# A change to a kernel

A Trainium2 kernel in Tile. Each change is traced through the code before it is run; then its result is given, and at the end why.

## The inputs

From the reference program:

~~~python
D_MODEL = 1024
BATCH = 1
SEQ = 2048
DEPTH = 1
N_MIXERS = 3
EPS = 1e-6
CONV_WIDTH = 3
E_CONV = 2 * D_MODEL
HEAD_DIM = 64
ATT_HEADS = D_MODEL // HEAD_DIM
E_ATT = ATT_HEADS * HEAD_DIM
DILATION_PATTERNS = ((128, 1), (512, 4), (2048, 16))
N_DIL_GROUPS = len(DILATION_PATTERNS)
ATT_BLOCK = 128
REL_BUCKETS = 32
REL_MAX_DIST = 2048
NEG_INF = -1e30
E_SSM = D_MODEL
SSM_GROUP = 16
SSM_GROUPS = E_SSM // SSM_GROUP
SSM_STATE = 64
DT_MIN = 0.001
DT_MAX = 0.1
kernel_name = 'hybrid_conv_dilattn_s5_adaln_trunk'
_drawn_inputs = setup_inputs
def setup_inputs(seed: int = 0) -> dict:
    key = jax.random.key(seed)
    ks = iter(jax.random.split(key, 64))
    def nrm(shape, scale):
        return jax.random.normal(next(ks), shape, jnp.float32) * scale
    D = D_MODEL
    inp = {}
    inp['x'] = nrm((BATCH, SEQ, D), 1.0)
    inp['c'] = nrm((BATCH, D), 1.0)
    inp['rel_bias'] = nrm((REL_BUCKETS, N_DIL_GROUPS * ATT_HEADS), 0.1)
    inp['final_g'] = 1.0 + nrm((D,), 0.01)
    def ada(prefix):
        inp[prefix + 'ada_w'] = nrm((D, 3 * D), 0.5 * D ** -0.5)
        inp[prefix + 'ada_b'] = nrm((3 * D,), 0.01)
    def conv_layer(prefix):
        ada(prefix)
        inp[prefix + 'w_in'] = nrm((D, 4 * E_CONV), D ** -0.5)
        inp[prefix + 'conv_w'] = nrm((CONV_WIDTH, E_CONV), CONV_WIDTH ** -0.5)
        inp[prefix + 'conv_b'] = nrm((E_CONV,), 0.01)
        inp[prefix + 'w_out'] = nrm((E_CONV, D), E_CONV ** -0.5)
    conv_layer('l0_')
    ada('l1_')
    inp['l1_w_in'] = nrm((D, (3 * N_DIL_GROUPS + 1) * E_ATT), D ** -0.5)
    inp['l1_w_out'] = nrm((E_ATT, D), E_ATT ** -0.5)
    ada('l2_')
    inp['l2_w_in'] = nrm((D, 2 * E_SSM), D ** -0.5)
    inp['l2_log_dt'] = jax.random.uniform(next(ks), (SSM_GROUPS,), jnp.float32, math.log(DT_MIN), math.log(DT_MAX))
    inp['l2_lambda_re'] = -0.5 + nrm((SSM_GROUPS, SSM_STATE), 0.01)
    inp['l2_lambda_im'] = math.pi * jnp.arange(SSM_STATE, dtype=jnp.float32)[None, :] + nrm((SSM_GROUPS, SSM_STATE), 0.01)
    inp['l2_b_re'] = nrm((SSM_GROUPS, SSM_STATE, SSM_GROUP), (2 * SSM_GROUP) ** -0.5)
    inp['l2_b_im'] = nrm((SSM_GROUPS, SSM_STATE, SSM_GROUP), (2 * SSM_GROUP) ** -0.5)
    inp['l2_c_re'] = nrm((SSM_GROUPS, SSM_GROUP, SSM_STATE), SSM_STATE ** -0.5)
    inp['l2_c_im'] = nrm((SSM_GROUPS, SSM_GROUP, SSM_STATE), SSM_STATE ** -0.5)
    inp['l2_d_skip'] = nrm((E_SSM,), 1.0)
    inp['l2_w_glu'] = nrm((E_SSM, E_SSM), E_SSM ** -0.5)
    inp['l2_b_glu'] = nrm((E_SSM,), 0.01)
    inp['l2_w_out'] = nrm((E_SSM, D), E_SSM ** -0.5)
    conv_layer('l3_')
    return inp
def setup_inputs(seed=0):
    import zlib
    import numpy as np
    out = dict(_drawn_inputs(seed))
    spreads = {}
    factors = {'final_g': 35.599, 'l0_ada_b': 5.339, 'l0_conv_b': 26.422}
    for name, (base, spread) in spreads.items():
        noise = np.random.default_rng([zlib.crc32(name.encode()), seed]).standard_normal(out[name].shape)
        drawn = base * np.exp(spread * noise) if base else spread * noise
        out[name] = jnp.asarray(drawn.astype(out[name].dtype))
    for name, factor in factors.items():
        out[name] = (out[name] * factor).astype(out[name].dtype)
    return out
~~~

## The kernel

This version passes the check below. Lines that stand in the diff are not repeated here, as marked.

~~~python
from contextlib import ExitStack
import concourse.bass as bass
import concourse.tile as tile
from concourse import mybir
from concourse.masks import make_identity
from concourse._compat import with_exitstack
F32 = mybir.dt.float32
F32R = mybir.dt.float32r
AF = mybir.ActivationFunctionType
ALU = mybir.AluOpType
P = 128
EPS = 1e-6
@with_exitstack
def trunk_kernel(ctx: ExitStack, tc: tile.TileContext, x, c, final_g, ada_w, ada_b,
                 w_in, conv_w, conv_b, w_out, out):
    nc = tc.nc
    S, D = x.shape
# ... lines 18 to 50 stand in the diff
    nc.scalar.activation(sc, c_sb, AF.Silu)
    ident = const.tile([P, P], F32, name="ident")
    make_identity(nc, ident)
    ones = const.tile([P, P], F32, name="ones")
    nc.vector.memset(ones, 1.0)
    ones_r = const.tile([P, P], F32R, name="ones_r")
    nc.vector.tensor_copy(ones_r, ones)
    nhalf = const.tile([P, 1], F32, name="nhalf")
    nc.vector.memset(nhalf, -0.5)
    tails = const.tile([P, NJ, CW - 1], F32, name="tails")
    nc.vector.memset(tails, 0.0)
    scale1 = const.tile([P, KD], F32, name="scale1")
# ... lines 63 to 74 stand in the diff
        nc.gpsimd.tensor_scalar(ms, ss[:, 0:1], ss[:, 1:2], EPS, ALU.add, ALU.add)
        rs = small.tile([P, 1], F32, name="rs", tag="rs")
        nc.gpsimd.tensor_tensor(rs, ms, nhalf, ALU.pow)
# ... lines 78 to 193 stand in the diff
            nc.tensor.transpose(ps[:, j * (CW + 1):(j + 1) * (CW + 1)], rs[j // KD][:CW + 1, i * P:(i + 1) * P],
# ... lines 195 to 474 stand in the diff
    nc = _bacc.Bacc("TRN2", target_bir_lowering=False, num_devices=1)
    args = [nc.dram_tensor(f"in_{n}_dram", shapes[n], F32, kind="ExternalInput").ap() for n in _INS]
    args[0] = args[0].rearrange("b s d -> (b s) d")
    o = nc.dram_tensor("out_0_dram", shapes['x'], F32, kind="ExternalOutput").ap()
    with tile.TileContext(nc) as tc:
        trunk_kernel(tc, *args, o.rearrange("b s d -> (b s) d"))
    return nc
def kernel(**inputs):
    import numpy as _np
    from concourse.bass_utils import run_bass_kernel_spmd as _run
    arrays = {n: _np.ascontiguousarray(inputs[n]) for n in _INS}
    nc = build({n: a.shape for n, a in arrays.items()})
    r = _run(nc, [{f"in_{n}_dram": a for n, a in arrays.items()}], core_ids=[0])
    return r.results[0]["out_0_dram"]
~~~

## The check

Each version is built for the chip and then run in the instruction-level simulator with its race detector on. The run must end, and the outputs must be finite and agree with the reference within bounds. A version can fail by a data race, a semaphore race, a deadlock, NaN or inf, wrong values, a read of memory that it has not written, or a refusal by the build. The simulator fills memory that was never written with NaN and refuses most reads of bytes that still belong to an earlier tile. Tile gives a tile its slot at its first write; tiles of one tag take their slots in the order in which the code first writes them, while other ready work may be reordered; a deadlock over slots is found when the kernel is built.

## Change 1, to the kernel above

~~~diff
--- before.py
+++ after.py
@@ -18,33 +18,31 @@
     E = w_out.shape[0]
     CW = conv_w.shape[0]
     KD = D // P
+    KH = KD // 2
     NJ = E // P
     CH = 512
     NH = 2
     SH = S // NH
-    NC = SH // CH
-    NT = SH // P
     ST = CH // P
+    NG = 2 * NJ
     U, GC, GB, Z = range(4)
-    QS = (Z, U, GC, GB)
     const = ctx.enter_context(tc.tile_pool(name="const", bufs=1))
-    hpool = ctx.enter_context(tc.tile_pool(name="hpool", bufs=NC * KD))
-    accp = ctx.enter_context(tc.tile_pool(name="accp", bufs=NT))
-    wpool = ctx.enter_context(tc.tile_pool(name="wpool", bufs=5))
+    opp = ctx.enter_context(tc.tile_pool(name="opp", bufs=32))
+    wp = ctx.enter_context(tc.tile_pool(name="wp", bufs=6))
     rawp = ctx.enter_context(tc.tile_pool(name="rawp", bufs=4))
-    wop = ctx.enter_context(tc.tile_pool(name="wop", bufs=2))
-    yp = ctx.enter_context(tc.tile_pool(name="yp", bufs=2))
-    elp = ctx.enter_context(tc.tile_pool(name="elp", bufs=8))
+    sp = ctx.enter_context(tc.tile_pool(name="sp", bufs=4))
+    elp = ctx.enter_context(tc.tile_pool(name="elp", bufs=11))
     small = ctx.enter_context(tc.tile_pool(name="small", bufs=4))
     psum = ctx.enter_context(tc.tile_pool(name="psum", bufs=8, space=bass.MemoryType.PSUM))
+    dram = ctx.enter_context(tc.tile_pool(name="dram", bufs=1, space=bass.MemoryType.DRAM))
     def bank():
         return psum.tile([P, 512], F32, name="ps", tag="ps")
     def raw(name="raw"):
         return rawp.tile([P, D], F32, name=name, tag="raw")
     def el(name):
         return elp.tile([P, CH + CW - 1], F32, name=name, tag="el")
-    def acc_slot(name):
-        return accp.tile([P, D], F32, name=name, tag="acc")
+    def op(name, dt=F32R):
+        return opp.tile([P, 2, CH], dt, name=name, tag="op")
     c_sb = const.tile([P, KD], F32, name="c_sb")
     nc.sync.dma_start(c_sb, c.rearrange("b (p r) -> (b p) r", p=P))
     sc = const.tile([P, KD], F32, name="sc")
@@ -63,12 +61,14 @@
     shift = const.tile([P, KD], F32, name="shift")
     gate = const.tile([P, D], F32, name="gate")
     cpar = const.tile([P, NJ, CW + 1], F32, name="cpar")
+    y_d = dram.tile([NJ, P, S], F32, name="y_d")
+    h_d = dram.tile([2, KD, P, CH], F32, name="h_d")
+    op_d = dram.tile([7, KH, P, 2, CH], F32, name="op_d")
     def warm_up(ps, a, n):
         for _ in range(n):
             nc.tensor.matmul(ps[:, :a.shape[1]], lhsT=a[:, :P], rhs=a, start=True, stop=True)
     def square_sum(ss, src, h):
-        cols = slice(h * 512, (h + 1) * 512)
-        nc.scalar.activation(el("sq")[:, :512], src[:, cols], AF.Square, scale=float(D) ** -0.5,
+        nc.scalar.activation(el("sq")[:, :512], src, AF.Square, scale=float(D) ** -0.5,
                              accum_out=ss[:, h:h + 1])
     def rstd(ss):
         ms = small.tile([P, 1], F32, name="ms", tag="ms")
@@ -78,116 +78,85 @@
         return rs
     def sums():
         return small.tile([P, 2], F32, name="ss", tag="ss")
-    def token_rows(hf, t):
-        return slice(hf * SH + t * P, hf * SH + (t + 1) * P)
-    def load_x(hf, ci, slot):
+    def load_x(ci):
         xs = []
         for t in range(ci * ST, (ci + 1) * ST):
-            a = slot("xn")
-            nc.sync.dma_start(a, x[token_rows(hf, t), :])
+            a = op("xn", F32)
+            nc.sync.dma_start(a.rearrange("p h n -> p (h n)"), x[t * P:(t + 1) * P, :])
             xs.append(a)
         return xs
-    def norm_x(xs, on_vector):
-        for i, a in enumerate(xs):
-            ss = sums()
-            for h in range(2):
-                square_sum(ss, a, h)
-            rs = rstd(ss)
-            if i < on_vector:
-                nc.vector.tensor_scalar_mul(a, a, rs)
-            else:
-                nc.scalar.activation(a, a, AF.Copy, scale=rs)
-    def turn_x(xns, k, ts=range(ST), tp=None):
-        tp = bank() if tp is None else tp
-        for t in ts:
-            nc.tensor.transpose(tp[:, t * P:(t + 1) * P], xns[t][:, k * P:(k + 1) * P], ident)
+    def norm_x(a):
+        ss = sums()
+        for h in range(2):
+            square_sum(ss, a[:, h], h)
+        nc.vector.tensor_scalar_mul(a, a, rstd(ss))
+    def turn_x(xns, k):
+        tp = bank()
+        for t, a in enumerate(xns):
+            nc.tensor.transpose(tp[:, t * P:(t + 1) * P], a[:, k // KH, k % KH * P:(k % KH + 1) * P], ident)
         return tp
-    def make_h(tp, k, on_scalar=False, sub=nc.gpsimd.tensor_sub):
-        h = el("h")[:, :CH]
-        hh = hpool.tile([P, CH], F32R, name="hh", tag="hh")
-        hl = hpool.tile([P, CH], F32R, name="hl", tag="hl")
-        for a in (hh, h) if on_scalar else (h,):
-            nc.scalar.activation(a, tp, AF.Identity, bias=shift[:, k:k + 1], scale=scale1[:, k:k + 1])
-        if not on_scalar:
-            nc.vector.tensor_copy(hh, h)
-        sub(hl, h, hh.bitcast(F32))
-        return hh, hl
-    def make_hs(xns, ks, subs=(nc.gpsimd.tensor_sub,)):
-        return [make_h(turn_x(xns, k), k, sub=subs[k % len(subs)]) for k in ks]
+    def make_h(a, tp, k):
+        nc.scalar.activation(a, tp, AF.Identity, bias=shift[:, k:k + 1], scale=scale1[:, k:k + 1])
+    def split(src, hi, lo, eng):
+        nc.scalar.copy(hi, src)
+        eng.tensor_sub(lo, src, hi.bitcast(F32))
+    def split_op(src, eng=nc.vector):
+        t = op("b")
+        split(src, t[:, 0], t[:, 1], eng)
+        return t
     ada_v = ada_w.rearrange("(p r) (t n) -> p r t n", p=P, t=3)
-    ada_n = [0]
-    def ada_slot():
-        ada_n[0] += 1
-        return yp.tile([P, 1024], F32, name="ada", tag=("yh", "yl")[ada_n[0] % 2])
-    MK = KD // 2
-    def mod_start(cols, t0, nt, tag):
-        m = wop.tile([P, nt, cols.stop - cols.start], F32, name="mod", tag=tag)
+    MC = 2 * P
+    AR = 2
+    def mod_start(k):
+        m = sp.tile([P, 2, MC], F32, name="mod", tag="sp")
         nc.vector.memset(m, 0.0)
-        nc.sync.dma_start(m[0:1], ada_b.rearrange("(o t n) -> o t n", o=1, t=3)[:, t0:t0 + nt, cols])
+        nc.sync.dma_start(m[0:1], ada_b.rearrange("(o t n) -> o t n", o=1, t=3)[:, 0:2, k * P:k * P + MC])
         return m
-    R = 1024 // (2 * P)
     def load_ada(k):
         tiles = []
-        for r0 in range(0, KD, R):
-            a = ada_slot().rearrange("p (r t n) -> p r t n", r=R, t=2)
+        for r in range(0, KD, AR):
+            a = op("ada", F32).rearrange("p r (t n) -> p r t n", t=2)
             for t in range(2):
-                nc.sync.dma_start(a[:, :, t, :], ada_v[:, r0:r0 + R, t, k * P:(k + 1) * P])
+                nc.sync.dma_start(a[:, :, t, :], ada_v[:, r:r + AR, t, k * P:k * P + MC])
             tiles.append(a)
-        return [tiles[r // R][:, r % R] for r in range(KD)]
-    def mod_cols(mods, k):
-        return mods[k // MK][:, :, k % MK * P:(k % MK + 1) * P]
-    def mod_sum(m, ada):
-        for r, a in enumerate(ada):
-            nc.vector.scalar_tensor_tensor(m, a, sc[:, r:r + 1], m, ALU.mult, ALU.add)
+        return tiles
+    def mod_sum(m, tiles):
+        for i, a in enumerate(tiles):
+            for r in range(AR):
+                nc.vector.scalar_tensor_tensor(m, a[:, r], sc[:, i * AR + r:i * AR + r + 1], m, ALU.mult, ALU.add)
     def mod_turn(m, k):
         ps = bank()
         for t in range(2):
-            nc.tensor.matmul(ps[:, t:t + 1], lhsT=m[:, t], rhs=ones[:, 0:1], start=True, stop=True)
-        mod_done(ps, k)
-    def mod_done(ps, k):
+            nc.tensor.matmul(ps[:, t:t + 1], lhsT=m[:, t, k % 2 * P:(k % 2 + 1) * P], rhs=ones[:, 0:1],
+                             start=True, stop=True)
         nc.scalar.copy(shift[:, k:k + 1], ps[:, 0:1])
         nc.scalar.add(scale1[:, k:k + 1], ps[:, 1:2], 1.0)
-    def mod_product(m, ada, rows):
-        ps = bank()
-        row = ps[0:1, 0:2 * P].rearrange("p (t n) -> p t n", t=2)
-        todo = [(sc[:, r:r + 1], ada[r]) for r in rows] + [(ones[:, 0:1], m)]
-        for n, (a, b) in enumerate(todo):
-            nc.tensor.matmul(row, lhsT=a, rhs=b, start=n == 0, stop=n == len(todo) - 1)
-        return row
-    def mod_product_turn(row, k):
-        sb = el("row")[0:1, 0:2 * P]
-        nc.scalar.copy(sb.rearrange("p (t n) -> p t n", t=2), row)
-        ps = bank()
-        for t in range(2):
-            nc.tensor.transpose(ps[:, t:t + 1], sb[:, t * P:(t + 1) * P], ident[0:1, 0:1])
-        mod_done(ps, k)
-    def gate_sum(m, rows):
-        for r in rows:
-            a = raw()
+    def make_gate():
+        m = op("gate_m", F32).rearrange("p h n -> p (h n)")
+        nc.vector.memset(m, 0.0)
+        nc.sync.dma_start(m[0:1], ada_b.rearrange("(o t n) -> o t n", o=1, t=3)[:, 2, :])
+        for r in range(KD):
+            a = op("ada_g", F32).rearrange("p h n -> p (h n)")
             nc.sync.dma_start(a, ada_v[:, r, 2, :])
             nc.vector.scalar_tensor_tensor(m, a, sc[:, r:r + 1], m, ALU.mult, ALU.add)
-    def gate_parts(m):
-        hi = wop.tile([P, D], F32R, name="m_hi", tag="wo_hi")
-        lo = wop.tile([P, D], F32R, name="m_lo", tag="wo_lo")
-        nc.scalar.copy(hi, m)
-        nc.gpsimd.tensor_sub(lo, m, hi.bitcast(F32))
-        return hi, lo
-    def spread_gate(parts):
+            yield
+        parts = [op("m_part").rearrange("p h n -> p (h n)") for _ in range(2)]
+        split(m, *parts, nc.vector)
+        yield
         for h in range(2):
             ps = bank()
             for n, a in enumerate(parts):
                 nc.tensor.matmul(ps, lhsT=ones_r, rhs=a[:, h * 512:(h + 1) * 512], start=n == 0, stop=n == 1)
             nc.scalar.copy(gate[:, h * 512:(h + 1) * 512], ps)
-    def load_conv():
+            yield
+    def make_conv():
         rs = []
         for h in range(E // D):
-            r = acc_slot("conv")
+            r = raw("conv")
             cols = slice(h * D, (h + 1) * D)
             nc.sync.dma_start(r[0:CW, :], conv_w[:, cols])
             nc.sync.dma_start(r[CW:CW + 1, :], conv_b[cols].unsqueeze(0))
             rs.append(r)
-        return rs
-    def turn_conv(rs):
         ps = bank()
         for j in range(NJ):
             i = j % KD
@@ -195,280 +164,365 @@
                                 ident[:CW + 1, :CW + 1])
         nc.vector.tensor_copy(cpar.rearrange("p j w -> p (j w)"), ps[:, :NJ * (CW + 1)])
     w_view = w_in.rearrange("(k p) (q j n) -> p k q j n", p=P, q=4, j=NJ)
-    def split(src, hi, lo, eng):
-        nc.scalar.copy(hi, src)
-        eng.tensor_sub(lo, src, hi.bitcast(F32))
-    class KWeights:
-        def __init__(self, j, qs, pool, tags):
-            self.j, self.qs = j, qs
-            self.n = len(qs) * P
-            self.raw = raw()[:, :2 * self.n]
-            self.parts = [pool.tile([P, 2 * self.n], F32R, name="w", tag=tag) for tag in tags]
-        def cols(self, k):
-            return slice(k % 2 * self.n, (k % 2 + 1) * self.n)
-        def load(self, k):
-            qs = self.qs
-            nc.sync.dma_start(self.raw[:, self.cols(k)].rearrange("p (q n) -> p q n", q=len(qs)),
-                              w_view[:, k, qs.start:qs.stop:qs.step, self.j, :])
-        def split(self, k, eng):
-            cols = self.cols(k)
-            split(self.raw[:, cols], *[t[:, cols] for t in self.parts], eng)
-        def at(self, k, q):
-            i = k % 2 * len(self.qs) + self.qs.index(q)
-            return [t[:, i * P:(i + 1) * P] for t in self.parts]
-    w_todo = []
-    w_ready = {}
-    def w_ahead(n=1):
-        for _ in range(min(n, len(w_todo))):
-            j, q = w_todo.pop(0)
-            r = raw()
-            nc.sync.dma_start(r.rearrange("p (k n) -> p k n", k=KD), w_view[:, :, q, j, :])
-            w_ready[j, q] = [wpool.tile([P, KD * P], F32R, name=tag, tag=tag) for tag in ("w_hi", "w_lo")]
-            split(r, *w_ready[j, q], nc.vector)
-    def w_by_q(j, q):
-        while (j, q) not in w_ready:
-            w_ahead()
-        parts = w_ready[j, q]
-        def at(k):
-            return [t[:, k * P:(k + 1) * P] for t in parts]
-        return at
-    def load_wo(j):
-        r = raw()
-        nc.sync.dma_start(r, w_out[j * P:(j + 1) * P, :])
-        nc.vector.tensor_mul(r, r, gate)
-        hi = wop.tile([P, D], F32R, name="wo_hi", tag="wo_hi")
-        lo = wop.tile([P, D], F32R, name="wo_lo", tag="wo_lo")
-        nc.scalar.copy(hi, r)
-        nc.gpsimd.tensor_sub(lo, r, hi.bitcast(F32))
-        return hi, lo
-    def mm_in(banks, w, hs, k):
-        hi, lo = w
-        for a, i in ((lo, 0), (hi, 0), (hi, 1)):
-            for ps, h in zip(banks, hs):
-                nc.tensor.matmul(ps, lhsT=a, rhs=h[k][i], start=(k == 0 and a is lo),
-                                 stop=(k == KD - 1 and i == 1))
+    OPERAND = {1: "A11", 2: "A12", 3: "S4", 4: "A22", 5: "S1", 6: "S2", 7: "S3"}
+    def rows(g):
+        return [(q, g // 2) for q in ((GC, GB) if g % 2 else (Z, U))]
+    class Weights:
+        def __init__(self, g, n=2):
+            self.a = []
+            for q, j in rows(g)[:n]:
+                r = raw()
+                nc.sync.dma_start(r.rearrange("p (k n) -> p k n", k=KD), w_view[:, :, q, j, :])
+                self.a.append([r[:, h * CH:(h + 1) * CH] for h in range(2)])
+            self.s = {}
+        def sum(self, name):
+            if name[0] == "A":
+                return self.a[int(name[1]) - 1][int(name[2]) - 1]
+            if name in self.s:
+                return self.s[name]
+            (a11, a12), (a21, a22) = self.a
+            if name == "S1":
+                d = sp.tile([P, CH], F32, name="s1", tag="sp")
+                nc.gpsimd.tensor_add(d, a21, a22)
+            elif name == "S2":
+                s1 = self.sum("S1")
+                d = sp.tile([P, CH], F32, name="s2", tag="sp")
+                nc.gpsimd.tensor_sub(d, s1, a11)
+            elif name == "S3":
+                d = a21
+                nc.gpsimd.tensor_sub(d, a11, a21)
+            else:
+                d = self.sum("S2")
+                nc.gpsimd.tensor_sub(d, a12, d)
+            self.s[name] = d
+            return d
+        def operand(self, p):
+            t = wp.tile([P, 2, CH], F32R, name="w", tag="w")
+            split(self.sum(OPERAND[p]), t[:, 0], t[:, 1], nc.vector)
+            return t
     PASSES = ((1, 0), (0, 0), (0, 1))
-    def mm_in_k(banks, ws, h, k, passes=PASSES):
-        for part, i in passes:
-            for ps, w in zip(banks, ws):
-                nc.tensor.matmul(ps, lhsT=w[part], rhs=h[k][i], start=(k == 0 and part == 1),
-                                 stop=(k == KD - 1 and i == 1))
+    def product(ps, w, b, first, last):
+        for k in range(KH):
+            for n, (i, m) in enumerate(PASSES):
+                nc.tensor.matmul(ps, lhsT=w[:, i, k * P:(k + 1) * P], rhs=b[k][:, m],
+                                 start=first and k == 0 and n == 0, stop=k == KH - 1 and n == 2,
+                                 skip_group_check=True)
     class Mixer:
-        def __init__(self, j):
-            self.j = j
-            self.sz, self.v, self.t = {}, {}, {}
-            self.yh = None
-        def take(self, q, ci, ps):
+        def __init__(self, hf, j):
+            self.hf, self.j = hf, j
+            self.sz, self.v, self.gc, self.gb = {}, {}, {}, {}
+        def finish(self):
             j = self.j
-            if q == Z:
-                self.sz[ci] = el("sz")[:, :CH]
-                nc.scalar.activation(self.sz[ci], ps, AF.Silu)
-            elif q == U:
-                self.v[ci] = el("v")
-                nc.scalar.copy(self.v[ci][:, 2:], ps)
-            elif q == GC:
+            for ci in range(2):
                 v = self.v[ci]
-                nc.vector.tensor_mul(v[:, 2:], ps, v[:, 2:])
-                nc.gpsimd.tensor_copy(v[:, 0:2], tails[:, j, :])
-                nc.gpsimd.tensor_copy(tails[:, j, :], v[:, CH:CH + 2])
+                left = tails[:, j, :] if ci == 0 else self.v[0][:, CH:CH + 2]
+                nc.gpsimd.tensor_copy(v[:, 0:2], left)
                 t = el("t")[:, :CH]
                 nc.scalar.activation(t, v[:, 2:], AF.Identity, bias=cpar[:, j, 3:4], scale=cpar[:, j, 2:3])
                 for w in (1, 0):
                     nc.vector.scalar_tensor_tensor(t, v[:, w:CH + w], cpar[:, j, w:w + 1], t, ALU.mult, ALU.add)
                 nc.gpsimd.tensor_mul(t, t, self.sz[ci])
-                self.t[ci] = t
+                nc.vector.tensor_mul(t, t, self.gb[ci])
+                r0 = self.hf * SH + ci * CH
+                nc.sync.dma_start(y_d[j, :, r0:r0 + CH], t)
+                yield
+            nc.gpsimd.tensor_copy(tails[:, j, :], self.v[1][:, CH:CH + 2])
+    mixers = {}
+    def mixer(hf, g):
+        if (hf, g // 2) not in mixers:
+            mixers[hf, g // 2] = Mixer(hf, g // 2)
+        return mixers[hf, g // 2]
+    class Pair:
+        def __init__(self, hf, g):
+            self.g, self.mx = g, mixer(hf, g)
+            self.ps = {}
+        def target(self, p):
+            name = {1: "A", 2: "A", 6: "B", 7: "D", 4: "D", 5: "C", 3: "C"}[p]
+            first = name not in self.ps
+            if first:
+                self.ps[name] = bank()
+            return self.ps[name], first
+        def run(self, p, w, bops):
+            ps, first = self.target(p)
+            product(ps, w, bops[p], first, True)
+            self.take(p, ps)
+        def keep_p1(self, a, eng=None):
+            self.u = a
+            (eng or nc.scalar.copy)(a, self.ps["A"])
+        def take_c11(self, a=None):
+            mx, ps = self.mx, self.ps["A"]
+            if self.g % 2 == 0:
+                mx.sz[0] = el("sz")[:, :CH] if a is None else a
+                nc.scalar.activation(mx.sz[0], ps, AF.Silu)
+            elif a is not None:
+                mx.gc[0] = a
+                nc.scalar.copy(a, ps)
             else:
-                t = self.t[ci]
-                cols = slice(ci * CH, (ci + 1) * CH)
-                if self.yh is None:
-                    self.yh = yp.tile([P, SH], F32R, name="yh", tag="yh")
-                    self.yl = yp.tile([P, SH], F32R, name="yl", tag="yl")
-                nc.vector.tensor_mul(t, ps, t)
-                nc.scalar.copy(self.yh[:, cols], t)
-                nc.gpsimd.tensor_sub(self.yl[:, cols], t, self.yh[:, cols].bitcast(F32))
-    def mm_out(parts, t, h, acc):
-        ps = bank()
-        cols = slice(h * 512, (h + 1) * 512)
-        rows = slice(t * P, (t + 1) * P)
-        todo = [(a, b) for mx, (hi, lo) in parts for a, b in ((mx.yl, hi), (mx.yh, hi), (mx.yh, lo))]
-        for n, (a, b) in enumerate(todo):
-            nc.tensor.matmul(ps, lhsT=a[:, rows], rhs=b[:, cols], start=n == 0, stop=n == len(todo) - 1)
-        nc.vector.tensor_add(acc[t][:, cols], acc[t][:, cols], ps)
-    def group(j, q, cis, hs):
-        w = w_by_q(j, q)
-        w_ahead()
-        banks = [bank() for _ in cis]
-        for k in range(KD):
-            mm_in(banks, w(k), [hs[ci] for ci in cis], k)
-        return list(zip(cis, banks))
-    def load_acc(hf):
-        return [a for ci in range(NC) for a in load_x(hf, ci, acc_slot)]
-    def finish(hf, t, acc, rs, fg):
+                nc.vector.tensor_mul(mx.v[0][:, 2:], ps, mx.v[0][:, 2:])
+        def take(self, p, ps):
+            mx, b = self.mx, self.g % 2
+            if p == 1:
+                self.keep_p1(el("u")[:, :CH])
+            elif p == 6:
+                nc.vector.tensor_add(self.u, ps, self.u)
+            elif p == 7:
+                t = el("gb" if b else "v")
+                if b:
+                    self.c22 = mx.gb[1] = t[:, :CH]
+                else:
+                    mx.v[1] = t
+                    self.c22 = t[:, 2:]
+                nc.vector.tensor_add(self.c22, ps, self.u)
+            elif p == 5:
+                nc.vector.tensor_add(self.c22, ps, self.c22)
+            elif p == 2:
+                self.take_c11()
+            elif p == 4:
+                t = el("gb" if b else "v")
+                if b:
+                    c21 = mx.gb[0] = t[:, :CH]
+                else:
+                    mx.v[0] = t
+                    c21 = t[:, 2:]
+                nc.vector.tensor_add(c21, ps, self.u)
+            else:
+                nc.vector.tensor_add(self.u, ps, self.u)
+                if b == 0:
+                    mx.sz[1] = self.u
+                    nc.scalar.activation(self.u, self.u, AF.Silu)
+                else:
+                    if 0 in mx.gc:
+                        nc.vector.tensor_mul(mx.v[0][:, 2:], mx.gc[0], mx.v[0][:, 2:])
+                    nc.vector.tensor_mul(mx.v[1][:, 2:], self.u, mx.v[1][:, 2:])
+    ORDER = (1, 6, 7, 5, 2, 4, 3)
+    EU = 3
+    early = [Pair(0, g) for g in list(range(0, 2 * EU, 2)) + list(range(1, 2 * EU, 2))]
+    for pr in early:
+        pr.target(1)
+    warm_up(early[-1].ps["A"], ones, 28)
+    x0 = load_x(0)
+    mods = [mod_start(k) for k in range(0, KD, 2)]
+    def load_early(k):
+        r = raw()[:, :2 * EU * P]
+        for i, q in enumerate((Z, GC)):
+            nc.sync.dma_start(r[:, i * EU * P:(i + 1) * EU * P].rearrange("p (j n) -> p j n", j=EU),
+                              w_view[:, k, q, 0:EU, :])
+        return r
+    def split_early(r):
+        hi, lo = [wp.tile([P, 2 * EU * P], F32R, name="we", tag="w") for _ in range(2)]
+        split(r, hi, lo, nc.gpsimd)
+        return hi, lo
+    ada = load_ada(0)
+    we = {k: load_early(k) for k in range(2)}
+    for a in x0:
+        norm_x(a)
+    h0 = {}
+    bops = {1: [], 2: []}
+    def half_block(n):
+        ts = [op("hr", F32) for _ in range(2)]
+        return [ts[k // 2][:, k % 2] for k in range(KH)]
+    b11, b21 = half_block("b11"), half_block("b21")
+    for k in range(KD):
+        if k % 2 == 0:
+            mod_sum(mods[k // 2], ada)
+            if k + 2 < KD:
+                ada = load_ada(k + 2)
+                for i in (k + 2, k + 3):
+                    we[i] = load_early(i)
+        mod_turn(mods[k // 2], k)
+        tp = turn_x(x0, k)
+        h = (b11 + b21)[k]
+        make_h(h, tp, k)
+        t = op("b")
+        make_h(t[:, 0], tp, k)
+        nc.vector.tensor_sub(t[:, 1], h, t[:, 0].bitcast(F32))
+        bops[1 if k < KH else 2].append(t)
+        w = split_early(we.pop(k))
+        for n, (i, m) in enumerate(PASSES):
+            for e, pr in enumerate(early):
+                nc.tensor.matmul(pr.ps["A"], lhsT=w[i][:, e * P:(e + 1) * P], rhs=t[:, m],
+                                 start=k == 0 and n == 0, stop=k % KH == KH - 1 and n == 2, skip_group_check=True)
+        if k == KH - 1:
+            keep = [op("keep", F32) for _ in range(2)]
+            for e, pr in enumerate(early):
+                a = keep[e // 2][:, e % 2] if e < 4 else el("u")[:, :CH]
+                pr.keep_p1(a, nc.scalar.copy if e % 2 else nc.vector.tensor_copy)
+    x1 = load_x(1)
+    keep = [op("keep", F32) for _ in range(2)]
+    for e, pr in enumerate(early):
+        pr.take_c11(None if e < EU else keep[(e - EU) // 2][:, (e - EU) % 2])
+    for a in x1:
+        norm_x(a)
+    b12, b22 = half_block("b12"), half_block("b22")
+    for k in range(KD):
+        make_h((b12 + b22)[k], turn_x(x1, k), k)
+    make_conv()
+    both = (nc.vector, nc.gpsimd)
+    def sums_of(k, b11, b12, b21, b22, t2):
+        nc.vector.tensor_sub(b11, b12, b11)
+        nc.vector.tensor_sub(t2, b22, b11)
+    t2 = [sp.tile([P, CH], F32, name="t2", tag="sp") for _ in range(KH)]
+    for k in range(KH):
+        nc.vector.tensor_sub(b11[k], b12[k], b11[k])
+        nc.vector.tensor_sub(t2[k], b22[k], b11[k])
+    bops[6] = [split_op(t2[k], both[k % 2]) for k in range(KH)]
+    for k in range(KH):
+        both[k % 2].tensor_sub(b12[k], b22[k], b12[k])
+    bops[7] = [split_op(b12[k], both[k % 2]) for k in range(KH)]
+    bops[5] = [split_op(b11[k], both[k % 2]) for k in range(KH)]
+    for k in range(KH):
+        both[k % 2].tensor_sub(b21[k], b21[k], t2[k])
+    bops[4] = [split_op(b21[k], both[k % 2]) for k in range(KH)]
+    bops[3] = [split_op(b22[k], both[k % 2]) for k in range(KH)]
+    def make_second():
+        for ci in range(2):
+            xs = load_x(2 + ci)
+            yield
+            for a in xs:
+                norm_x(a)
+                yield
+            for k in range(KD):
+                a = el("h2")[:, :CH]
+                make_h(a, turn_x(xs, k), k)
+                nc.sync.dma_start(h_d[ci, k], a)
+                yield
+        for k in range(KH):
+            (b11, b21), (b12, b22) = ab = [op("hr", F32).rearrange("p h n -> h p n") for _ in range(2)]
+            for ci in range(2):
+                for i in range(2):
+                    nc.sync.dma_start(ab[ci][i], h_d[ci, k + i * KH])
+            yield
+            def put(p, src):
+                t = split_op(src)
+                nc.sync.dma_start(op_d[p - 1, k], t.bitcast(F32))
+            put(1, b11)
+            yield
+            put(2, b21)
+            yield
+            put(3, b22)
+            yield
+            t2 = el("t2")[:, :CH]
+            nc.vector.tensor_sub(b11, b12, b11)
+            put(5, b11)
+            yield
+            nc.vector.tensor_sub(t2, b22, b11)
+            put(6, t2)
+            yield
+            nc.vector.tensor_sub(b12, b22, b12)
+            put(7, b12)
+            yield
+            nc.vector.tensor_sub(b21, b21, t2)
+            put(4, b21)
+            yield
+    work = [(0, g, p) for g in range(2 * EU) for p in ORDER if p not in (1, 2)]
+    work += [(0, g, p) for g in range(2 * EU, NG) for p in ORDER]
+    work += [(1, g, p) for g in range(NG) for p in ORDER]
+    pairs = {(0, pr.g): pr for pr in early}
+    weights, ready = {}, {}
+    AHEAD = 4
+    def prepare(n):
+        if n >= len(work):
+            return
+        hf, g, p = work[n]
+        for d in (0, 1):
+            i = (hf * NG + g + d)
+            if i < 2 * NG and i not in weights:
+                weights[i] = Weights(i % NG)
+        ready[n] = weights[hf * NG + g].operand(p)
+    def side():
+        yield from make_gate()
+        yield from make_second()
+    jobs = [side()]
+    for n in range(AHEAD):
+        prepare(n)
+    second = {}
+    for n, (hf, g, p) in enumerate(work):
+        prepare(n + AHEAD)
+        if (hf, g) not in pairs:
+            pairs[hf, g] = Pair(hf, g)
+        pr = pairs[hf, g]
+        pr.run(p, ready.pop(n), second if hf else bops)
+        if hf == 0 and g == NG - 1:
+            i = ORDER.index(p)
+            for q in ORDER[i:i + 1]:
+                second[q] = []
+                for k in range(KH):
+                    t = op("b")
+                    nc.sync.dma_start(t.bitcast(F32), op_d[q - 1, k])
+                    second[q].append(t)
+        if p == ORDER[-1]:
+            del pairs[hf, g]
+            weights.pop(hf * NG + g, None)
+            if g % 2:
+                jobs.insert(0, pr.mx.finish())
+                del mixers[hf, g // 2]
+        if n % 2 == 0 or len(jobs) > 1:
+            while jobs:
+                if next(jobs[0], StopIteration) is StopIteration:
+                    jobs.pop(0)
+                    continue
+                break
+    for j in jobs:
+        for _ in j:
+            pass
+    wo = []
+    def load_wo(j):
+        r = raw()
+        nc.sync.dma_start(r, w_out[j * P:(j + 1) * P, :])
+        parts = [op("wo").rearrange("p h n -> p (h n)") for _ in range(2)]
+        split(r, *parts, nc.vector)
+        wo.append(parts)
+    fg = [sp.tile([P, 512], F32, name="fg", tag="sp") for _ in range(2)]
+    for h in range(2):
+        nc.sync.dma_start(fg[h], final_g[h * 512:(h + 1) * 512].partition_broadcast(P))
+    JQ = 4
+    def load_y(t):
+        parts = []
+        for j0 in range(0, NJ, 2 * JQ):
+            r = raw("yr").rearrange("p (j n) -> p j n", n=P)
+            nc.sync.dma_start(r, y_d[j0:j0 + 2 * JQ, :, t * P:(t + 1) * P].rearrange("j p n -> p j n"))
+            for i in range(2):
+                hi = wp.tile([P, JQ, P], F32R, name="yh", tag="w")
+                lo = elp.tile([P, JQ, P], F32R, name="yl", tag="el")
+                split(r[:, i * JQ:(i + 1) * JQ], hi, lo, nc.vector)
+                parts.append((hi, lo))
+        return parts
+    def mm_out(ps, parts, j, h):
+        hi, lo = [a[:, j % JQ, :] for a in parts[j // JQ]]
+        wh, wl = [a[:, h * 512:(h + 1) * 512] for a in wo[j]]
+        for n, (a, b) in enumerate(((lo, wh), (hi, wh), (hi, wl))):
+            nc.tensor.matmul(ps, lhsT=a, rhs=b, start=j == 0 and n == 0, stop=j == NJ - 1 and n == 2)
+    def finish(t, banks):
+        xa = raw("xa")
+        nc.sync.dma_start(xa, x[t * P:(t + 1) * P, :])
+        ss = sums()
         for h in range(2):
             cols = slice(h * 512, (h + 1) * 512)
-            a, g = acc[t][:, cols], fg[h][:, :512]
-            if h == 0 or t == NT - 1:
-                nc.vector.scalar_tensor_tensor(a, a, rs, g, ALU.mult, ALU.mult)
-            else:
-                nc.scalar.activation(a, a, AF.Copy, scale=rs)
-                nc.gpsimd.tensor_mul(a, a, g)
-            nc.sync.dma_start(out[token_rows(hf, t), cols], a)
-    def last_products(hf, acc, parts, between):
-        fg = []
+            a = el("a")[:, :512]
+            nc.vector.tensor_mul(a, banks[h], gate[:, cols])
+            nc.gpsimd.tensor_add(xa[:, cols], xa[:, cols], a)
+            square_sum(ss, xa[:, cols], h)
+        rs = rstd(ss)
         for h in range(2):
-            a = el("fg")
-            nc.sync.dma_start(a[:, :512], final_g[h * 512:(h + 1) * 512].partition_broadcast(P))
-            fg.append(a)
-        todo = []
-        for t in range(NT):
-            ss = sums()
-            for h in range(2):
-                mm_out(parts, t, h, acc)
-                square_sum(ss, acc[t], h)
-            todo.append((t, acc, rstd(ss)))
-            if t > 1:
-                finish(hf, *todo.pop(0), fg)
-            between(t)
-        for a in todo:
-            finish(hf, *a, fg)
-    early = [(0, q) for q in QS] + [(1, Z), (1, U)]
-    first = [bank() for _ in early]
-    warm_up(first[-1], ones, 28)
-    x0 = load_x(0, 0, acc_slot)
-    mods = [mod_start(slice(b * MK * P, (b + 1) * MK * P), 0, 2, "wo_hi") for b in range(KD // MK)]
-    gate_m = mod_start(slice(0, D), 2, 1, "wo_lo")[:, 0]
-    norm_x(x0, 3)
-    w_first = ([], [])
-    def load_first(k):
-        if k % 2 == 0:
-            w_first[0].append(KWeights(0, range(4), wpool, ("w_hi", "w_lo")))
-            w_first[1].append(KWeights(1, range(U, Z + 1, Z - U), hpool, ("hh", "hl")))
-        for w in w_first:
-            w[-1].load(k)
-    def split_first(k, eng):
-        for w in w_first:
-            w[k // 2].split(k, eng)
-    def first_products(k, passes=PASSES):
-        mm_in_k(first, [w_first[j][k // 2].at(k, q) for j, q in early], h0, k, passes)
-    h0 = []
-    ada = load_ada(0)
-    load_first(0)
-    tp = bank()
-    for t in range(ST - 1):
-        turn_x(x0, 0, (t,), tp)
-        warm_up(first[-1], ones, 1)
-    mod_sum(mod_cols(mods, 0), ada[:R])
-    row = mod_product(mod_cols(mods, 0), ada, range(R, KD))
-    turn_x(x0, 0, (ST - 1,), tp)
-    split_first(0, nc.vector)
-    ada = load_ada(1)
-    for k in range(KD):
-        ahead = 2 if 0 < k < 3 else 0
-        if k == 0:
-            mod_product_turn(row, k)
-            warm_up(first[-1], w_first[0][0].parts[1][:, :CH], 8)
-        else:
-            tp = turn_x(x0, k)
-            first_products(k - 1, PASSES[:ahead])
-            mod_turn(mod_cols(mods, k), k)
-        if k + 1 < KD:
-            mod_sum(mod_cols(mods, k + 1), ada)
-            if k + 2 < KD:
-                ada = load_ada(k + 2)
-            load_first(k + 1)
-        else:
-            w_todo += [(1, q) for q in (GC, Z, U, GB)] + [(j, q) for j in range(2, NJ) for q in QS]
-            w_ahead()
-            x1 = load_x(0, 1, acc_slot)
-        h0.append(make_h(tp, k, on_scalar=True))
-        if k + 1 < KD:
-            split_first(k + 1, nc.gpsimd)
-        if k == 2:
-            conv = load_conv()
-        if k == 5:
-            turn_conv(conv)
-        if k == KD - 1:
-            norm_x(x1, ST)
-        if k > 0:
-            first_products(k - 1, PASSES[ahead:])
-    first_products(KD - 1)
-    mixers = [Mixer(0), Mixer(1)]
-    first = dict(zip(early, first))
-    for j, q in ((0, Z), (0, U), (1, Z), (1, U)):
-        mixers[j].take(q, 0, first[j, q])
-    h1 = make_hs(x1, range(2))
-    (_, third), = group(1, GC, (0,), [h0])
-    h1 += make_hs(x1, range(2, 3))
-    for q in (GC, GB):
-        mixers[0].take(q, 0, first[0, q])
-    mixers[1].take(GC, 0, third)
-    w_ahead()
-    second = [bank() for q in QS]
-    for k in range(KD):
-        if k >= len(h1):
-            h1 += make_hs(x1, (k,))
-        mm_in_k(second, [w_first[0][k // 2].at(k, q) for q in QS], h1, k)
-    for q, ps in zip(QS, second):
-        mixers[0].take(q, 1, ps)
-    acc = load_acc(0)
-    hs = [h0, h1]
-    both = tuple(range(NC))
-    by_q = [(q, both) for q in QS]
-    by_chunk = [(q, (ci,)) for ci in range(NC) for q in QS]
-    for hf in range(NH):
-        more = hf + 1 < NH
-        prev = None
-        for j in range(1 if hf == 0 else 0, NJ):
-            begin = hf == 0 and j == 1
-            last = j == NJ - 1
-            mx = mixers[1] if begin else Mixer(j)
-            units = [] if j == 0 or last else [(t, h) for t in range(NT) for h in range(2)]
-            groups = by_q
-            if begin:
-                groups = [(q, (1,)) for q in (Z, U, GC)] + [(GB, both)]
-            elif j == 0 or last:
-                groups = by_chunk
-            for g, (q, cis) in enumerate(groups):
-                for ci, ps in group(j, q, cis, hs):
-                    mx.take(q, ci, ps)
-                if begin and g < 2:
-                    gate_sum(gate_m, range(g * KD // 2, (g + 1) * KD // 2))
-                if begin and g == 2:
-                    spread_gate(gate_parts(gate_m))
-                    prev = (mixers[0], load_wo(0))
-                if g == (0 if last else len(groups) - 2):
-                    wo = load_wo(j)
-                if not begin or g > 2:
-                    n = -(-len(units) // (len(groups) - g))
-                    for u in units[:n]:
-                        mm_out([prev], *u, acc)
-                    units = units[n:]
-                if last and more and g == 2:
-                    xs = load_x(hf + 1, 0, raw)
-                    norm_x(xs, 2)
-                    nh = []
-                if last and more and g > len(QS):
-                    nh += make_hs(xs, range(len(nh), min(KD, len(nh) + 3)))
-                if hf > 0 and j == 0 and g in (1, 2):
-                    hs[1] += make_hs(xs, range(len(hs[1]), len(hs[1]) + KD // 2),
-                                     (nc.gpsimd.tensor_sub, nc.vector.tensor_sub))
-            if last:
-                if more:
-                    w_todo += [(j, q) for j in range(NJ) for q in QS]
-                    w_ahead()
-                def between(t):
-                    nonlocal xs
-                    if more and t < 3:
-                        w_ahead()
-                    elif more and t == 4:
-                        xs = load_x(hf + 1, 1, raw)
-                    elif more and t == 6:
-                        norm_x(xs, 2)
-                last_products(hf, acc, [prev, (mx, wo)], between)
-                if more:
-                    acc = load_acc(hf + 1)
-                    hs = [nh, []]
-            prev = (mx, wo)
+            a = xa[:, h * 512:(h + 1) * 512]
+            nc.vector.scalar_tensor_tensor(a, a, rs, fg[h], ALU.mult, ALU.mult)
+            nc.sync.dma_start(out[t * P:(t + 1) * P, h * 512:(h + 1) * 512], a)
+    NT = S // P
+    blocks = [[0, 1]] + [[t] for t in range(2, NT)]
+    ys = {t: load_y(t) for t in blocks[0]}
+    for b, ts in enumerate(blocks):
+        banks = {t: [bank() for _ in range(2)] for t in ts}
+        for j in range(NJ):
+            if j >= len(wo):
+                load_wo(j)
+            for t in ts:
+                for h in range(2):
+                    mm_out(banks[t][h], ys[t], j, h)
+            if j == NJ // 2 and b + 1 < len(blocks):
+                for t in blocks[b + 1]:
+                    ys[t] = load_y(t)
+        for t in ts:
+            finish(t, banks[t])
 _INS = ['x', 'c', 'final_g', 'l0_ada_w', 'l0_ada_b', 'l0_w_in', 'l0_conv_w', 'l0_conv_b', 'l0_w_out']
 def build(shapes):
     import concourse.bacc as _bacc
~~~

### Trace

1. Hunks in order (KD=8, KH=4, NJ=16, CH=512, NG=32, EU=3).
- Pools: `opp` (32 slots, tag "op", [P,2,512], 4096 B), `wp` (6), `sp` (4), `elp` 8→11, a DRAM pool; `hpool`, `accp`, `wpool`, `wop`, `yp` go.
- DRAM tiles `y_d`, `h_d`, `op_d`; `square_sum` takes a slice.
- Helpers: x, ada, gate and split tiles move to tag "op"; `mod_start` to "sp"; `make_conv` to "raw".
- Main hunk: the input product becomes seven block products (`Weights`, `Pair`, `bops`); an early phase holds six PSUM banks; `make_second` stages operands through `h_d` and `op_d`; `y` goes through `y_d`; the output product is a separate phase.

2. Does SBUF hold it? Bytes per partition, each tile rounded to 32:
- const 32+32+3×512+32+128+32+32+4096+256 = 6176
- opp 32×4096 = 131072
- wp 6×4096 = 24576
- rawp 4×4096 = 16384
- sp 4×2048 = 8192
- elp 11×2080 = 22880
- small 3×4×32 = 384

The total is 209664. The Trainium skill, "SBUF — State Buffer", gives about 208 KiB usable. The same sum for the passing version gives 211616. It fits with about 3,200 B spare.

3. Early phase, PSUM. Six `pr.target(1)` banks stay live through k=0..7. Each trip adds one bank in `mod_turn` and one in `turn_x`: 8 of 8. ScalarE reads both within the trip (`nc.scalar.copy(shift...)`, `make_h`), which releases them. At k=3 `keep_p1` reads bank A, and k=4..7 add to it with `start` false. The Trainium skill, "PSUM — Partial Sum Buffer", allows a synchronised read in the middle of a group and says `last_mm` leaves the written bits set. Bank A ends as P1+P2.

4. Early phase, other tags.
- "sp": four `mods`, the last read by `mod_turn` at k=7, before the four `t2` are written.
- "raw": `we[0..1]`, plus 2 and 3 loaded at k=0, makes 4. At k=2, 0 and 1 have been split, so 4 and 5 take their slots.
- "w": 2 per trip of 6.
- Columns: `load_early` lays Z j=0..2 then GC j=0..2. `early` is g=0,2,4,1,3,5, and `rows(g)[0]` is Z for even g, GC for odd. They agree.

5. Algebra. After the subtractions b11=B12−B11 (T1), t2=B22−T1 (T2), b12=B22−B12 (T3), b21=B21−T2 (−T4). With `ORDER` 1,6,7,5,2,4,3:
- u=P1+P6
- c22=P7+u, then +P5, read from bank C before P3 is added
- c21 = bank D + u = P7+A22·(−T4)+u
- c12 = bank C (P5+P3) + u

In-place weights: S3 overwrites `a21` at p=7, after S1 read it at p=6. S4 overwrites S2 at p=3, after operand 6 was split. The sums are those of the seven-product scheme.

6. Tag "op", by hand, up to the end of the early loop. The written tiles are `x0` 4, `ada` 4 at a time, `b11`/`b21` 2+2 (`half_block` packs k=0,1 in one tile and k=2,3 in another), `bops[1]`/`bops[2]` 4+4, and first `keep` 2. `x0` and `ada` are released by k=7, which leaves 4+8+2 = 14. `x1` adds 4: 18. The second `keep` is written at e=3,4 (`keep[0]`) and e=5 (`keep[1][:, 0]`): 20. `b12`, `b22` add 4: 24. `x1` is released after the last `turn_x(x1, 7)`: 20 live.

7. Tag "op", the five `split_op` lists. Each call takes one `op("b")`.
- `bops[6]`: reads `t2` (tag "sp"): 24.
- `bops[7]`: 25, 26, first `b12` tile freed 25, 26, 27, second freed: 26.
- `bops[5]`: the same pattern over `b11`: peak 29, end 28.
- `bops[4]`: over `b21`: 29, 30, 29, 30, 31, end 30.
- `bops[3] = [split_op(b22[k], ...)]`: k=0 gives 31, k=1 gives 32, the first `b22` tile is freed, 31. k=2 gives 32. k=3 needs one more.

At k=3 the holders are 27 operand tiles, 4 `keep` tiles and the second `b22` tile, 32 in all. That `b22` tile is the source of `nc.scalar.copy(hi, src)`, the very write that needs the slot. The demand is 33 against `bufs=32`.

8. Can reordered work release any of the 32 holders first?
- First `keep[0]` holds `u` of g=0 and g=2; first `keep[1]` holds `u` of g=4 and g=1. Each `u` is touched in the last branch of `take`, `nc.vector.tensor_add(self.u, ps, self.u)` at p=3. There `ps` comes from `product(ps, w, bops[3], ...)`, which at k=3 reads `bops[3][3]`.
- The second `keep` tiles hold `mx.gc[0]`. They are read in `nc.vector.tensor_mul(mx.v[0][:, 2:], mx.gc[0], ...)`, and that line does not read the p=3 bank. For g=1 it needs `mx.v[0]` from p=4 of g=0, which can run. The same tile also holds gc of g=3, which needs p=4 of g=2, `work[13]`. The other tile needs p=4 of g=4, `work[23]`.
- Reaching `work[13]` needs its "w" tile. These are first written in code order, 6 slots. `work[4]` (g=0, p=3) and `work[9]` (g=1, p=3) keep two slots, so the rest could cycle, and "w" alone does not block.

9. Step 8 left that route open; test it against PSUM and "el". Bank C of a pair is written at p=5 and held until p=3, so C of g=0, g=1 and g=2 stay: 3 of 8, which does not block. On "el" (11) the early phase holds `u` of g=3 and g=5 and three `sz`: 5. g=0 adds `v` twice (7) and g=1 adds `gb` twice (9). Next in write order on that tag come the `el("t")` tiles of `pr.mx.finish()`, inserted after n=9 and stepped at n=9 and n=10. The second tile is first written by an activation on `self.v[1][:, 2:]`, traced after `nc.vector.tensor_mul(mx.v[1][:, 2:], self.u, ...)` at p=3 of g=1, so it depends on `bops[3][3]`. The `el("v")` of g=2 at p=7 (n=11) and p=4 (n=13) follow it in code order and cannot be written. `mx.v[0]` of mixer 1, and that of mixer 2 later in the same order, never exist, so gc of g=3 and g=5 stay unread and both tiles stay held.

10. The 27 operand tiles have their last readers at g=31 of the first half, behind the same blocked "el" order. No holder can be released, and the cycle closes: `bops[3][3]` waits on an "op" slot, and every slot waits on `bops[3][3]`.

11. Remaining places, briefly. `y_d`, `h_d` and `op_d` are each written under their names before they are read, provided `side()` has finished by g=31: it has under 100 yields against about 200 trips stepped at least every second one. GpSimd operands (among them `a21`, `t`, `xa`, `a`, `tails`) are all in SBUF, and each VectorE line has at most one PSUM input. On `skip_group_check`, on unpacking the view `"p h n -> h p n"`, and on a DMA into `t.bitcast(F32)`, the Trainium skill does not say; the verdict does not rest on them.

12. Weighing. Space, banks, indices and algebra close. The "op" count of step 7 is certain on every schedule, by steps 8 to 10, and a slot deadlock is found at build, before any value is computed. A refusal at one of the new forms in step 11 would come earlier but is only possible. The forecast is a deadlock over "op" slots at `bops[3]`, k=3.

Verdict before the run: it deadlocks (chance of passing: 6 in 100).

### Result

The version deadlocked.

~~~text
DeadlockException: Deadlock detected!
Tile b_817 (needed by I-818, InstTensorCopy from kernel.py::101) is waiting for a slot of tag 'op' of pool 'opp' (bufs=32); all of that tag's slots are held by b_258, b_294, b_356, b_392, b_464, b_500, b_544, b_580, b_752, b_755, b_758, b_761, b_768, b_771, b_774, b_777, b_780, b_783, b_786, b_789, b_796, b_799, b_802, b_805, b_808, b_811, b_814, hr_667, keep_417, keep_418, keep_613, keep_614.
Tile raw_1317 (needed by I-1318, InstDMACopy from kernel.py::175) is waiting for a slot of tag 'raw' (without tag= or offset=, a tile's tag is its name) of pool 'rawp' (bufs=4); all of that tag's slots are held by raw_1090, raw_1092, raw_1196, raw_1198.
Tile w_1200 (needed by I-1205, InstTensorCopy from kernel.py::101) is waiting for a slot of tag 'w' (without tag= or offset=, a tile's tag is its name) of pool 'wp' (bufs=6); all of that tag's slots are held by w_1038, w_1064, w_1158, w_1178, w_845, w_953.
If the tiles on a line above must be live at the same time, raise bufs= for their tag or give some of them another tag.
  line 540, in kernel: nc = build({n: a.shape for n, a in arrays.items()})
  line 533, in build: with tile.TileContext(nc) as tc:
~~~

## Trying a fix

Step 7 found it: b_817 is `bops[3][3]`, blocked by 27 `b` tiles, hr_667 and four `keep` tiles. One of the second `keep` pair, likely keep_614, holds a single half, the saved gc of g=5. A repair must free one "op" slot; that half fits "el".

~~~diff
--- before.py
+++ after.py
@@ -349,7 +349,13 @@
                 pr.keep_p1(a, nc.scalar.copy if e % 2 else nc.vector.tensor_copy)
     x1 = load_x(1)
-    keep = [op("keep", F32) for _ in range(2)]
+    keep = op("keep", F32)
     for e, pr in enumerate(early):
-        pr.take_c11(None if e < EU else keep[(e - EU) // 2][:, (e - EU) % 2])
+        if e < EU:
+            a = None
+        elif e < EU + 2:
+            a = keep[:, e - EU]
+        else:
+            a = el("gc")[:, :CH]
+        pr.take_c11(a)
     for a in x1:
         norm_x(a)
~~~

`bops[3][3]` now makes 32 of 32. Afterwards 31 "op" slots are held; the spare, the second `keep` and the first `keep[0]`, freed after mixer 1, give the three slots of `gate_m` and both `m_part` tiles before the bank written after n=18. "el" starts at 6 and peaks at 11 of 11 with the first `t`, whose slot frees independently. Space is unchanged. Values and later slot orders remain unproved by any run. Chance of passing: 72 in 100.

The patched version passed the check.

The run confirms that one slot less in the second `keep` list is enough: the build found no deadlock and the outputs agreed. The patch cures the fault, keeps the whole change, and gives up one of 11 "el" slots from the early phase until the p=3 step of g=5. The gate's need for three "op" slots was counted, not tested alone, and the patched version was not run on a chip.

## Why change 1 failed

The rule comes from the code and the check: a slot returns only after its tile's last access, and tiles of one tag are first written in code order. A source tile therefore counts beside the tile that is split from it. Before the change the split halves of the input product's operands went to `hpool` and `wpool`, and the normalised rows to `accp` or "raw", so no single tag carried them all.

Step 8 names the use of `u` at p=3, which is not its last for even g: `mx.sz[1] = self.u` keeps it until `nc.gpsimd.tensor_mul(t, t, self.sz[ci])` in `finish`. That only lengthens the hold on the first `keep` pair.

On a chip. The build stops while the instructions are being ordered, so no program exists and nothing reaches a chip.

The trace in hindsight. Step 7 decided it, with its 33 against 32. Step 8 holds in saying that "w" alone does not block, and step 9 found the "el" order that does. Step 11 is loose but true in "under 100 yields against about 200 trips": the yields of `side()` are 11+26+32 = 69, and the first half has 30+182 = 212 trips. The patched version leaves the three forms left open in step 11 as they were, and it passed the check.

To carry over. When many long-lived tiles move under one pool tag, count the live tiles at each first write, including a source tile that cannot be released until the new tile is written. Check whether half-used tiles take a whole slot, and whether any holder can be released without the blocked write.
